# Triangular-inverse doubling levels in the RWKV chunk scan: two four-head groups merged into one eight-head pass, with PSUM banks and semaphore counts rearranged

A Trainium2 kernel in raw Bass, reviewed for correctness before it was run.

## The reference

~~~python
import jax, jax.numpy as jnp
from jax import lax
import numpy as np
D_MODEL = 1024
BATCH = 1
SEQ = 512
DEPTH = 1
DEC_BATCH = 8
DEC_SEQ = 1
PAST_LEN = 4096
PAGE_SIZE = 128
HEAD_DIM = 64
N_HEADS_TOTAL = D_MODEL // HEAD_DIM
N_ATT_HEADS = N_HEADS_TOTAL // 2
N_RWKV_HEADS = N_HEADS_TOTAL - N_ATT_HEADS
ATT_WIDTH = N_ATT_HEADS * HEAD_DIM
RWKV_WIDTH = N_RWKV_HEADS * HEAD_DIM
DIL_PATTERNS = ((128, 1), (512, 4), (2048, 16))
MAX_WIN = max(w for w, _ in DIL_PATTERNS)
Q_BLOCK = 128
DECAY_LORA = max(32, int(round(1.8 * D_MODEL ** 0.5 / 32.0)) * 32)
AAA_LORA = max(32, int(round(1.8 * D_MODEL ** 0.5 / 32.0)) * 32)
GATE_LORA = max(32, int(round(0.6 * D_MODEL ** 0.8 / 32.0)) * 32)
D_FF = 256 * int(round(8 * D_MODEL / 3 / 256))
CONV_W = 3
LN_EPS = 1e-5
GN_EPS = 64e-5
ALPHA = (2.0 * DEPTH) ** 0.25
BETA = (8.0 * DEPTH) ** -0.25
RW_SPLITS = (RWKV_WIDTH, 2 * RWKV_WIDTH, 3 * RWKV_WIDTH, 3 * RWKV_WIDTH + DECAY_LORA, 3 * RWKV_WIDTH + DECAY_LORA + AAA_LORA)
RW_COLS = 3 * RWKV_WIDTH + DECAY_LORA + AAA_LORA + GATE_LORA
IN_COLS = 3 * ATT_WIDTH + RW_COLS
kernel_name = 'hymba_dilated_alibi_rwkv7_convffn_deepnorm_step'
def layer_norm(x, g, b):
    xf = x.astype(jnp.float32)
    mu = jnp.mean(xf, -1, keepdims=True)
    xc = xf - mu
    var = jnp.mean(xc * xc, -1, keepdims=True)
    return (xc * lax.rsqrt(var + LN_EPS) * g + b).astype(x.dtype)
def alibi_slopes(n):
    return jnp.exp2(-8.0 * jnp.arange(1, n + 1, dtype=jnp.float32) / n)
def dilated_window_attention(q, k_all, v_all, prefix):
    B, T, H, Dh = q.shape
    slopes = alibi_slopes(H)
    scale = HEAD_DIM ** -0.5
    pad = ((0, 0), (MAX_WIN, 0), (0, 0), (0, 0))
    k_pad = jnp.pad(k_all, pad)
    v_pad = jnp.pad(v_all, pad)
    qb = Q_BLOCK if T % Q_BLOCK == 0 else T
    nb = T // qb
    q_blocks = q.reshape(B, nb, qb, H, Dh).transpose(1, 0, 2, 3, 4)
    starts = prefix + jnp.arange(nb, dtype=jnp.int32) * qb
    def one_block(args):
        q_blk, start = args
        pos = start + jnp.arange(qb, dtype=jnp.int32)
        lses, outs = [], []
        for win, dil in DIL_PATTERNS:
            dist = jnp.arange(win // dil + 1, dtype=jnp.int32) * dil
            idx = pos[:, None] - dist[None, :]
            kg = jnp.take(k_pad, idx + MAX_WIN, axis=1)
            vg = jnp.take(v_pad, idx + MAX_WIN, axis=1)
            s = jnp.einsum('bqhd,bqnhd->bhqn', q_blk, kg, preferred_element_type=jnp.float32) * scale
            s = s - slopes[:, None, None] * dist.astype(jnp.float32)
            s = jnp.where((idx >= 0)[None, None], s, -jnp.inf)
            lse = jax.nn.logsumexp(s, axis=-1)
            p = jnp.exp(s - lse[..., None])
            outs.append(jnp.einsum('bhqn,bqnhd->bqhd', p, vg.astype(jnp.float32)))
            lses.append(lse)
        lse_all = jnp.stack(lses)
        wts = jnp.exp(lse_all - jax.nn.logsumexp(lse_all, axis=0, keepdims=True))
        wts = jnp.transpose(wts, (0, 1, 3, 2))[..., None]
        return jnp.sum(wts * jnp.stack(outs), axis=0).astype(q.dtype)
    out = lax.map(one_block, (q_blocks, starts))
    return out.transpose(1, 0, 2, 3, 4).reshape(B, T, H, Dh)
def rwkv7_time_mix(rw, wkv0, w0, w_lora_up, a0, a_lora_up, g_lora_up, k_k, k_a, r_k, gn_w, gn_b):
    f32 = jnp.float32
    B, T, _ = rw.shape
    r, k, v, w_low, a_low, g_low = jnp.split(rw.astype(f32), RW_SPLITS, axis=-1)
    w_log = -jax.nn.softplus(-(w0 + jnp.tanh(w_low) @ w_lora_up)) - 0.5
    decay = jnp.exp(-jnp.exp(w_log))
    a = jax.nn.sigmoid(a0 + a_low @ a_lora_up)
    g = jax.nn.sigmoid(g_low) @ g_lora_up
    heads = lambda t: t.reshape(B, T, N_RWKV_HEADS, HEAD_DIM)
    kk = heads(k * k_k)
    kk = kk / jnp.maximum(jnp.linalg.norm(kk, axis=-1, keepdims=True), 1e-12)
    k = heads(k * (1.0 + (a - 1.0) * k_a))
    r, v, decay, a = heads(r), heads(v), heads(decay), heads(a)
    def step(S, inp):
        r_t, w_t, k_t, v_t, kk_t, a_t = inp
        sa = jnp.einsum('bhvk,bhk->bhv', S, -kk_t)
        S = S * w_t[:, :, None, :] + sa[..., None] * (kk_t * a_t)[:, :, None, :] + v_t[..., None] * k_t[:, :, None, :]
        return S, jnp.einsum('bhvk,bhk->bhv', S, r_t)
    xs = tuple(jnp.swapaxes(t, 0, 1) for t in (r, decay, k, v, kk, a))
    S_T, ys = lax.scan(step, wkv0.astype(f32), xs)
    y = jnp.swapaxes(ys, 0, 1)
    mu = jnp.mean(y, -1, keepdims=True)
    yc = y - mu
    y = yc * lax.rsqrt(jnp.mean(yc * yc, -1, keepdims=True) + GN_EPS)
    y = y.reshape(B, T, RWKV_WIDTH) * gn_w + gn_b
    bonus = jnp.sum(r * k * r_k, -1, keepdims=True) * v
    y = (y + bonus.reshape(B, T, RWKV_WIDTH)) * g
    return y, S_T
def token_mixer(x, x_prev_row, k_cache, v_cache, wkv0, w_in, mu_shift, w0, w_lora_up, a0, a_lora_up,
                g_lora_up, k_k, k_a, r_k, gn_w, gn_b, w_out):
    B, T, _ = x.shape
    x_ext = jnp.concatenate([x_prev_row[:, None, :].astype(x.dtype), x], axis=1)
    proj = x_ext @ w_in
    cur = proj[:, 1:]
    q = cur[..., :ATT_WIDTH].reshape(B, T, N_ATT_HEADS, HEAD_DIM)
    k = cur[..., ATT_WIDTH:2 * ATT_WIDTH].reshape(B, T, N_ATT_HEADS, HEAD_DIM)
    v = cur[..., 2 * ATT_WIDTH:3 * ATT_WIDTH].reshape(B, T, N_ATT_HEADS, HEAD_DIM)
    if k_cache is None:
        k_all, v_all, prefix = k, v, 0
    else:
        k_all = jnp.concatenate([k_cache.astype(k.dtype), k], axis=1)
        v_all = jnp.concatenate([v_cache.astype(v.dtype), v], axis=1)
        prefix = k_cache.shape[1]
    att = dilated_window_attention(q, k_all, v_all, prefix)
    rw_cur = cur[..., 3 * ATT_WIDTH:]
    rw_prev = proj[:, :-1, 3 * ATT_WIDTH:]
    rw = rw_cur + (rw_prev - rw_cur) * mu_shift
    y_rw, wkv_T = rwkv7_time_mix(rw, wkv0, w0, w_lora_up, a0, a_lora_up, g_lora_up, k_k, k_a, r_k, gn_w, gn_b)
    mixed = jnp.concatenate([att.reshape(B, T, ATT_WIDTH).astype(jnp.float32), y_rw], axis=-1)
    return mixed.astype(x.dtype) @ w_out, k, v, wkv_T.astype(x.dtype)
def conv_ffn(x, conv_prev, w_ffn_in, conv_w, conv_b, w_ffn_out):
    hu = x @ w_ffn_in
    gate_pre, up = hu[..., :D_FF], hu[..., D_FF:]
    ext = jnp.concatenate([conv_prev.astype(gate_pre.dtype), gate_pre], axis=1)
    c = lax.conv_general_dilated(ext, conv_w[:, None, :].astype(ext.dtype), window_strides=(1,), padding='VALID',
                                 dimension_numbers=('NWC', 'WIO', 'NWC'), feature_group_count=D_FF) + conv_b
    h = jax.nn.silu(c) * up
    return h @ w_ffn_out, ext[:, -(CONV_W - 1):]
def decoder_layer(x, x_prev_row, k_cache, v_cache, wkv0, conv_prev, w_in, mu_shift, w0, w_lora_up, a0,
                  a_lora_up, g_lora_up, k_k, k_a, r_k, gn_w, gn_b, w_out, ln1_g, ln1_b, w_ffn_in, conv_w,
                  conv_b, w_ffn_out, ln2_g, ln2_b):
    h, k_new, v_new, wkv_T = token_mixer(x, x_prev_row, k_cache, v_cache, wkv0, w_in, mu_shift, w0, w_lora_up,
                                         a0, a_lora_up, g_lora_up, k_k, k_a, r_k, gn_w, gn_b, w_out)
    x1 = layer_norm(ALPHA * x + h, ln1_g, ln1_b)
    f, conv_T = conv_ffn(x1, conv_prev, w_ffn_in, conv_w, conv_b, w_ffn_out)
    y = layer_norm(ALPHA * x1 + f, ln2_g, ln2_b)
    return y, k_new, v_new, x[:, -1, :], wkv_T, conv_T
def setup_inputs(seed: int = 0) -> dict:
    key = jax.random.key(seed)
    ks = jax.random.split(key, 32)
    f32 = jnp.float32
    nrm = lambda k, shape, s: s * jax.random.normal(k, shape, f32)
    wbuf = min(MAX_WIN, PAST_LEN)
    col_scale = np.ones((IN_COLS,), np.float32)
    col_scale[2 * ATT_WIDTH:3 * ATT_WIDTH] = BETA
    col_scale[3 * ATT_WIDTH + 2 * RWKV_WIDTH:3 * ATT_WIDTH + 3 * RWKV_WIDTH] = BETA
    L = DEPTH
    return {
        'x_prompt': nrm(ks[0], (BATCH, SEQ, D_MODEL), 1.0),
        'x_sample': nrm(ks[1], (DEC_BATCH, DEC_SEQ, D_MODEL), 1.0),
        'cache_k_win': nrm(ks[2], (L, DEC_BATCH, wbuf, N_ATT_HEADS, HEAD_DIM), 1.0),
        'cache_v_win': nrm(ks[3], (L, DEC_BATCH, wbuf, N_ATT_HEADS, HEAD_DIM), BETA),
        'state_shift': nrm(ks[4], (L, DEC_BATCH, D_MODEL), 1.0),
        'state_wkv': nrm(ks[5], (L, DEC_BATCH, N_RWKV_HEADS, HEAD_DIM, HEAD_DIM), 0.3),
        'state_conv': nrm(ks[6], (L, DEC_BATCH, CONV_W - 1, D_FF), BETA),
        'w_in': nrm(ks[7], (L, D_MODEL, IN_COLS), D_MODEL ** -0.5) * jnp.asarray(col_scale),
        'mu_shift': jax.random.uniform(ks[8], (L, RW_COLS), f32, 0.1, 0.9),
        'w0': jax.random.uniform(ks[9], (L, RWKV_WIDTH), f32, -6.0, -1.0),
        'w_lora_up': nrm(ks[10], (L, DECAY_LORA, RWKV_WIDTH), 0.1 * DECAY_LORA ** -0.5),
        'a0': nrm(ks[11], (L, RWKV_WIDTH), 0.1),
        'a_lora_up': nrm(ks[12], (L, AAA_LORA, RWKV_WIDTH), 0.5 * AAA_LORA ** -0.5),
        'g_lora_up': nrm(ks[13], (L, GATE_LORA, RWKV_WIDTH), GATE_LORA ** -0.5),
        'k_k': 0.85 + nrm(ks[14], (L, RWKV_WIDTH), 0.02),
        'k_a': 1.0 + nrm(ks[15], (L, RWKV_WIDTH), 0.02),
        'r_k': nrm(ks[16], (L, N_RWKV_HEADS, HEAD_DIM), 0.1),
        'gn_w': 1.0 + nrm(ks[17], (L, RWKV_WIDTH), 0.02),
        'gn_b': nrm(ks[18], (L, RWKV_WIDTH), 0.01),
        'w_out': nrm(ks[19], (L, D_MODEL, D_MODEL), BETA * D_MODEL ** -0.5),
        'ln1_g': 1.0 + nrm(ks[20], (L, D_MODEL), 0.02),
        'ln1_b': nrm(ks[21], (L, D_MODEL), 0.01),
        'w_ffn_in': nrm(ks[22], (L, D_MODEL, 2 * D_FF), BETA * D_MODEL ** -0.5),
        'conv_w': nrm(ks[23], (L, CONV_W, D_FF), CONV_W ** -0.5),
        'conv_b': nrm(ks[24], (L, D_FF), 0.01),
        'w_ffn_out': nrm(ks[25], (L, D_FF, D_MODEL), BETA * D_FF ** -0.5),
        'ln2_g': 1.0 + nrm(ks[26], (L, D_MODEL), 0.02),
        'ln2_b': nrm(ks[27], (L, D_MODEL), 0.01),
    }
def reference(x_prompt, x_sample, cache_k_win, cache_v_win, state_shift, state_wkv, state_conv, w_in, mu_shift,
              w0, w_lora_up, a0, a_lora_up, g_lora_up, k_k, k_a, r_k, gn_w, gn_b, w_out, ln1_g, ln1_b, w_ffn_in,
              conv_w, conv_b, w_ffn_out, ln2_g, ln2_b):
    hp, hs = x_prompt, x_sample
    Bp = hp.shape[0]
    kp_l, vp_l, ks_l, vs_l, sp_l, ss_l, wp_l, ws_l, cp_l, cs_l = [], [], [], [], [], [], [], [], [], []
    for l in range(DEPTH):
        lw = (w_in[l], mu_shift[l], w0[l], w_lora_up[l], a0[l], a_lora_up[l], g_lora_up[l], k_k[l], k_a[l],
              r_k[l], gn_w[l], gn_b[l], w_out[l], ln1_g[l], ln1_b[l], w_ffn_in[l], conv_w[l], conv_b[l],
              w_ffn_out[l], ln2_g[l], ln2_b[l])
        zero_row = jnp.zeros((Bp, D_MODEL), hp.dtype)
        zero_wkv = jnp.zeros((Bp, N_RWKV_HEADS, HEAD_DIM, HEAD_DIM), hp.dtype)
        zero_conv = jnp.zeros((Bp, CONV_W - 1, D_FF), hp.dtype)
        x_in_p = hp
        hp, kp, vp, sp, wp, cp = decoder_layer(x_in_p, zero_row, None, None, zero_wkv, zero_conv, *lw)
        hs, kn, vn, sn, wn, cn = decoder_layer(hs, state_shift[l], cache_k_win[l], cache_v_win[l], state_wkv[l],
                                               state_conv[l], *lw)
        n_keep = min(MAX_WIN, kp.shape[1])
        kp_l.append(kp[:, kp.shape[1] - n_keep:])
        vp_l.append(vp[:, vp.shape[1] - n_keep:])
        ks_l.append(kn)
        vs_l.append(vn)
        sp_l.append(sp)
        ss_l.append(sn)
        wp_l.append(wp)
        ws_l.append(wn)
        cp_l.append(cp)
        cs_l.append(cn)
    k_win_prompt = jnp.stack(kp_l)
    v_win_prompt = jnp.stack(vp_l)
    k_new_sample = jnp.stack(ks_l)
    v_new_sample = jnp.stack(vs_l)
    shift_prompt = jnp.stack(sp_l)
    shift_sample = jnp.stack(ss_l)
    wkv_prompt = jnp.stack(wp_l)
    wkv_sample = jnp.stack(ws_l)
    conv_prompt = jnp.stack(cp_l)
    conv_sample = jnp.stack(cs_l)
    return (hp, hs, k_win_prompt, v_win_prompt, k_new_sample, v_new_sample, shift_prompt, shift_sample,
            wkv_prompt, wkv_sample, conv_prompt, conv_sample)
_drawn_inputs = setup_inputs
def setup_inputs(seed=0):
    import zlib
    import numpy as np
    out = dict(_drawn_inputs(seed))
    spreads = {}
    factors = {'w_lora_up': 8.0,
     'k_k': 8.146,
     'gn_w': 26.909,
     'gn_b': 54.001,
     'ln1_g': 8.063,
     'ln1_b': 14.948,
     'conv_b': 31.032,
     'ln2_g': 7.63,
     'ln2_b': 17.294,
     'cache_k_win': 2.867,
     'r_k': 4.464}
    for name, (base, spread) in spreads.items():
        noise = np.random.default_rng([zlib.crc32(name.encode()), seed]).standard_normal(out[name].shape)
        drawn = base * np.exp(spread * noise) if base else spread * noise
        out[name] = __import__('jax').numpy.asarray(drawn.astype(out[name].dtype))
    for name, factor in factors.items():
        out[name] = (out[name] * factor).astype(out[name].dtype)
    return out
~~~

## The kernel before

This version passed the check below.

Parts that the change does not touch are left out, as marked.

~~~python
import math
from contextlib import ExitStack
import numpy as np
import concourse.bass as bass
from concourse import mybir
F32 = mybir.dt.float32
F32R = mybir.dt.float32r
ALU = mybir.AluOpType
ACT = mybir.ActivationFunctionType
AX = mybir.AxisListType.X
P = 128
D = 1024
T = 512
B = 8
HD = 64
H = 8
AW = H * HD
KT = D // P
FF = 2816
FT = FF // P
GL = 160
PAST = 2048
TB = T // P
CC = AW // P
XC = T + 2 * B
XH = XC // 2
TC = T + B
TH = TC // 2
ALPHA = 2.0 ** 0.25
LN_EPS = 1e-5
GN_EPS = 64e-5
DEC = math.exp(-0.5)
NEG = -1e30
N_ATT = 3 * CC
IN_ORDER = list(range(N_ATT)) + [24, 25, 26] + list(range(N_ATT, N_ATT + 3 * CC))
N_IN = len(IN_ORDER)
J_WA, J_G = 0, 1
J_KK, J_R, J_K, J_V = (3 + i * CC for i in range(4))
N_RW = N_IN - N_ATT
DOWN = [(0, 8), (8, 15), (15, 22)]
S_OUT = N_IN
S_FF = S_OUT + KT
S_DOWN = S_FF + 2 * FT
N_SLOTS = S_DOWN + 3 * KT
NPAR = N_RW + 7 * CC + 4 * KT + 4 * FT + 2 + 4
NSB = 3
NKV = 3
UNITS = TB * H
CH = 64
NCH = T // CH
NLEV = 6
C_MU = 0
C_W0 = C_MU + N_RW
C_A0 = C_W0 + CC
C_KK = C_A0 + CC
C_KA = C_KK + CC
C_RK = C_KA + CC
C_GW = C_RK + CC
C_GB = C_GW + CC
# ... lines 60 to 63 left out
C_CW = C_L2B + KT
C_CB = C_CW + 3 * FT
C_EPS = C_CB + FT
C_QUAD = C_EPS + 2
# ... lines 68 to 73 left out
def shape_constants():
# ... lines 75 to 103 left out
    c["sbias"] = np.tile(sb.reshape(H, NSB * P), (B, 1)).astype(np.float32)
# ... lines 105 to 108 left out
def layer(nc, a):
# ... lines 110 to 112 left out
    def sem(name):
        return perm.enter_context(nc.semaphore(name))
    def sb(stack, name, shape, dt=F32):
        return stack.enter_context(nc.sbuf_tensor(name, shape, dt))
    banks = perm.enter_context(nc.psum_tensor("banks", [P, 8, 512], F32))
# ... lines 118 to 210 left out
    GW = T + 2 + B + 3 * B
# ... lines 212 to 353 left out
    TICKS = UNITS + 2
    FIRST_TICK = N_ATT + 2
    PER_SLOT = 3
# ... lines 357 to 456 left out
    def _(pool):
        own = settled(pool)
        def w_low(s):
            n = plan[s][2]
            pool.wait_ge(w_hi_ready, s + 1)
            pool.tensor_tensor(w_lo[:, s % 2, 0:n * P], w_raw[:, s % 2, 0:n * P],
                               w_hi[:, s % 2, 0:n * P].bitcast(F32), ALU.subtract).then_inc(w_lo_ready, 1)
            own(w_lo_ready)
        pool.memset(pre[:, :, 0:1], 0.0).then_inc(pre_zero, 1)
# ... lines 466 to 494 left out
        step(swt[:, :, :], vals(ssa[:, 0, :]), keys(5), ALU.mult)
        step(swk, swk, swt[:, :, :], ALU.subtract)
        step(swt[:, :, :], vals(sval[:, :]), keys(2), ALU.mult)
        step(swk, swk, swt[:, :, :], ALU.add)
# ... lines 499 to 503 left out
        for c in range(0, KT, 2):
            pool.wait_ge(ln_hi, c + 1)
            pool.tensor_tensor(x1_lo[:, c, :], z[:, c, :], x1_hi[:, c, :].bitcast(F32), ALU.subtract)\
                .then_inc(ln_lo_even, 1)
            own(ln_lo_even)
# ... lines 509 to 511 left out
    def _(ac):
        own = settled(ac)
        def w_high(s):
            n = plan[s][2]
            ac.wait_ge(w_landed[s % 2], 16 * (s // 2 + 1))
            if s >= 2:
                ac.wait_ge(slot_used, s - 1)
            ac.activation(w_hi[:, s % 2, 0:n * P], w_raw[:, s % 2, 0:n * P], ACT.Copy).then_inc(w_hi_ready, 1)
            own(w_hi_ready)
        for k in range(KT):
            ac.dma_start(att[:, k, :], a["x"][:, k, :]).then_inc(x_landed[k], 16)
        w_high(0)
        for k in range(KT):
            ac.wait_ge(x_landed[k], 16)
            ac.activation(x_hi[:, k, :], att[:, k, :], ACT.Copy).then_inc(x_hi_ready, 1)
            own(x_hi_ready)
        def in_copy(o):
            ac.wait_ge(slot_used, done(o))
            ps = bank2(o)[:, :, 0:XH]
            if o < N_ATT:
                if o == 0:
                    ac.wait_ge(x_lo_ready, KT)
                ac.activation(att[:, o, :].rearrange("p (a b) -> p a b", a=2), ps, ACT.Copy).then_inc(in_copied, 1)
                own(in_copied)
            else:
                j = o - N_ATT
                if j >= 2:
                    ac.wait_ge(rw_ready, j - 1)
                ac.activation(pre[:, j % 2, 1:1 + XC].rearrange("p (a b) -> p a b", a=2), ps, ACT.Copy)\
                    .then_inc(in_copied, 1)
                own(in_copied)
        def v_tok_copy(tb):
            ac.wait_ge(v_tok_ps, tb + 1)
            ac.activation(vtok[:, tb, :], banks[:, 5, :], ACT.Copy).then_inc(v_tok, 1)
            own(v_tok)
        def att_exp(u):
# ... lines 548 to 552 left out
        def pt_copy(u):
            n = (u // H + 1) * P
            ac.wait_ge(a_probs_t, u + 1)
            if u >= 2:
                ac.wait_ge(a_pv, u - 1)
            ac.activation(pt[:, u % 2, 0:n], banks[:, 5, 0:n], ACT.Copy).then_inc(a_pt, 1)
            own(a_pt)
        def spread_copy(b):
            ac.wait_ge(s_qb, b + 1)
            if b >= 1:
                ac.wait_ge(s_prod, b)
            ac.activation(qs[:, :], banks[:, 7, :], ACT.Copy).then_inc(s_qs, 1)
            own(s_qs)
        def att_mix(q):
            ac.wait_ge(a_back, q + 1)
            ac.activation(mixa_hi[:, :, q * P:q * P + P], banks[:, 6, :].rearrange("p (c t) -> p c t", c=CC),
                          ACT.Copy).then_inc(a_mix_hi, 1)
            own(a_mix_hi)
        def att_tick(k):
# ... lines 572 to 577 left out
        def rows_copy(i):
            ac.wait_ge(s_rows_ps, i + 1)
            ac.activation(srow[:, i * AW:(i + 1) * AW], banks[0:B, 7, :], ACT.Copy).then_inc(s_rows, 1)
            own(s_rows)
        for s in range(N_IN + 1):
# ... lines 583 to 586 left out
            if s == FIRST_TICK - 1:
                for tb in range(TB):
                    v_tok_copy(tb)
                for i in range(3):
# ... lines 591 to 605 left out
        for c in range(CC):
            for i, (dst, bias) in enumerate(((yy, C_W0), (aa, C_A0))):
# ... lines 608 to 611 left out
                own(lora_out)
        for tb in range(TB):
            ac.wait_ge(vt_ps, tb + 1)
            ac.activation(vt[:, tb, :], banks[:, 6, :], ACT.Copy).then_inc(vt_done, 1)
            own(vt_done)
        ac.wait_ge(s_pback, 1)
        ac.activation(sprob[:, :, :], banks[:, 7, 0:NSB * B * H].rearrange("p (t n) -> p t n", t=NSB), ACT.Copy)\
            .then_inc(s_prob, 1)
        own(s_prob)
        for c in range(CC):
            ac.wait_ge(kk_in, c + 1)
            if c >= 1:
                ac.wait_ge(kk_ps, c)
            ac.activation(tmp[:, 0, :], rw[:, J_KK + c, :], ACT.Square).then_inc(kk_sq, 1)
            own(kk_sq)
            ac.wait_ge(kk_cl, c + 1)
            ac.activation(tmp[:, 1, :], tmp[:, 1, :], ACT.Sqrt).then_inc(kk_rt, 1)
            own(kk_rt)
        ac.wait_ge(ga_done, 6)
        ac.activation(gath[:, :, 1, :], gath[:, :, 1, :], ACT.Exp, scale=-DEC).then_inc(ga_exp, 1)
        own(ga_exp)
        def decays(c):
            ac.wait_ge(ends_in, c + 1)
            if c >= 2:
                ac.wait_ge(qb_done, 4 * (c - 1))
            for i, sign in enumerate((-DEC, DEC)):
                ac.activation(edec[:, c % 2, i, :, :], cum[:, c, :, :], ACT.Exp, scale=sign).then_inc(edec_done, 1)
                own(edec_done)
        decays(0)
        decays(1)
        ac.wait_ge(ga_ps, 1)
        ac.activation(sixr[:, :], banks[0:6 * B, 6, :], ACT.Copy).then_inc(ga_row, 1)
        own(ga_row)
        ac.wait_ge(s_sum, 1)
        ac.activation(mixa_hi[:, :, T:TC], banks[:, 7, 0:CC * B].rearrange("p (c b) -> p c b", c=CC), ACT.Copy)\
            .then_inc(s_mix_hi, 1)
        own(s_mix_hi)
        def x0_copy(n):
            for g in range(2):
                ac.wait_ge(x0_ps, 2 * n + g + 1)
                ac.activation(xx[:, 4 * g:4 * g + 4, 0, :],
                              banks[:, 4 + g, 0:256].rearrange("p (h s) -> p h s", h=4), ACT.Copy).then_inc(x0_done, 1)
                own(x0_done)
        def b1_copy(n):
            ac.wait_ge(b1_ps, n + 1)
            ac.activation(rhs2[:, :, HD:2 * HD], banks[:, 2, :].rearrange("p (h v) -> p h v", h=H), ACT.Copy)\
                .then_inc(b1_done, 1)
            own(b1_done)
        def wu_copy(n):
            for g in range(2):
                ac.wait_ge(wu_ps, 2 * n + g + 1)
                ac.activation(nwu[:, 4 * g:4 * g + 4, :], banks[:, 2 + g, :].rearrange("p (h v) -> p h v", h=4),
                              ACT.Copy, scale=-1.0).then_inc(wu_done, 1)
                own(wu_done)
        def ny_copy(n):
            ac.wait_ge(ny_ps, n + 1)
            for j in range(2):
                ac.activation(nv[:, j, :], banks[:, 2 + j, 0:256], ACT.Copy).then_inc(nv_done, 1)
                own(nv_done)
            for j in range(2):
                q = 2 * n + j
                ac.activation(yy[:, :, q * CH:(q + 1) * CH],
                              banks[:, 2 + j, 256:512].rearrange("p (c t) -> p c t", c=CC), ACT.Copy)\
                    .then_inc(y0_done, 1)
                own(y0_done)
        def token_copy(n):
            for i in range(3):
                ac.wait_ge(bt_ps, 3 * n + i + 1)
                src = banks[:, 6 + i % 2, :]
                if i < 2:
                    ac.activation((atok if i == 0 else ktok)[:, :], src, ACT.Copy).then_inc(bt_done, 1)
                else:
                    ac.activation(rhs2[:, :, 0:HD], src.rearrange("p (h k) -> p h k", h=H), ACT.Copy)\
                        .then_inc(bt_done, 1)
                own(bt_done)
# ... lines 687 to 693 left out
        for c in range(CC):
            ac.activation(rw[:, J_V + c, :], rw[:, J_V + c, :], ACT.Identity, bias=col(C_GB + c)).then_inc(vb_done, 1)
            own(vb_done)
        for n in range(TB):
            if n >= 1:
                b1_copy(n - 1)
                wu_copy(n - 1)
                ny_copy(n - 1)
            token_copy(n)
            if n + 1 < TB:
                x0_copy(n + 1)
        ac.wait_ge(y_rows_ps, 1)
        ac.activation(yy[:, :, T + 1:XC:2], banks[:, 4, 0:CC * B].rearrange("p (c b) -> p c b", c=CC), ACT.Copy)\
            .then_inc(y_dec, 1)
        own(y_dec)
        b1_copy(TB - 1)
        wu_copy(TB - 1)
        ny_copy(TB - 1)
        def gn_square(c):
            ac.wait_ge(gn_c, c + 1)
# ... lines 714 to 722 left out
        def gn_high(c):
            ac.wait_ge(gn_o, c + 1)
            ac.activation(mixb_hi[:, c, 0:T], yy[:, c, 0:T], ACT.Copy).then_inc(gn_hi, 1)
            own(gn_hi)
            ac.activation(mixb_hi[:, c, T:TC], yy[:, c, T + 1:XC:2], ACT.Copy).then_inc(gn_hi, 1)
            own(gn_hi)
        gn_square(0)
# ... lines 730 to 741 left out
        def norm_act(k):
# ... lines 743 to 753 left out
            if k == 0:
                for c in range(KT):
                    ac.wait_ge(ln_o, c + 1)
                    ac.activation(x1_hi[:, c, :], z[:, c, :], ACT.Copy).then_inc(ln_hi, 1)
                    own(ln_hi)
        norm_act(0)
        for f in range(FT):
# ... lines 761 to 763 left out
            if f >= 2:
                ac.wait_ge(cv_ready, f - 1)
                ac.wait_ge(tail_done, f - 1)
            ac.activation(gp[:, f % 2, 2:2 + TC].rearrange("p (a b) -> p a b", a=2), bank2(o)[:, :, 0:TH], ACT.Copy)\
                .then_inc(gp_ready, 1)
            own(gp_ready)
# ... lines 770 to 777 left out
            ac.wait_ge(hh_ready, f + 1)
            ac.activation(h_hi[:, f, :], hh[:, :], ACT.Copy).then_inc(h_hi_ready, 1)
            own(h_hi_ready)
        for s in range(S_DOWN + 2, N_SLOTS):
# ... lines 782 to 784 left out
    def _(ve):
# ... lines 786 to 795 left out
        for k in range(KT):
            ve.wait_ge(x_hi_ready, k + 1)
            tt(x_lo[:, k, :], att[:, k, :], x_hi[:, k, :].bitcast(F32), ALU.subtract).then_inc(x_lo_ready, 1)
            own(x_lo_ready)
        ve.wait_ge(const_landed, 16 * 12)
        ve.wait_ge(pre_zero, 1)
        def shift(j):
            ve.wait_ge(in_copied, N_ATT + j + 1)
            cur, prev = pre[:, j % 2, 1:1 + XC], pre[:, j % 2, 0:XC]
            out = rw[:, j + CC * (j >= J_KK), :]
            link(tt(out, prev, cur, ALU.subtract))
            stt(out, out, col(C_MU + j), cur, ALU.mult, ALU.add).then_inc(rw_ready, 1)
            own(rw_ready)
        def soft(u):
            q, h = divmod(u, H)
            n = (q + 1) * P
            off = T - n
# ... lines 813 to 822 left out
        def norm(q):
# ... lines 824 to 827 left out
            tt(onrm[:, :].rearrange("p (h d) -> p h d", d=HD), banks[:, 6, :].rearrange("p (h d) -> p h d", d=HD),
               rinv[:, q * H:(q + 1) * H].unsqueeze(2).broadcast_to([P, H, HD]), ALU.mult).then_inc(a_norm, 1)
            own(a_norm)
        def mix_lo(q):
            ve.wait_ge(a_mix_hi, q + 1)
            tt(mixa_lo[:, :, q * P:q * P + P], banks[:, 6, :].rearrange("p (c t) -> p c t", c=CC),
               mixa_hi[:, :, q * P:q * P + P].bitcast(F32), ALU.subtract).then_inc(a_mix_lo, 1)
            own(a_mix_lo)
        def att_tick(k):
# ... lines 837 to 876 left out
        for c in range(CC):
# ... lines 878 to 899 left out
            ve.wait_ge(bo_ps, c + 1)
            ve.wait_ge(vt_done, TB)
            tt(v.rearrange("p (a b) -> p a b", a=2), banks[:, 2 * (c % 2):2 * (c % 2) + 2, 0:XH],
               v.rearrange("p (a b) -> p a b", a=2), ALU.mult).then_inc(bo_done, 1)
# ... lines 904 to 911 left out
        for c in range(CC):
            x = cum[:, c, :, :]
            tt(x, x, refs[:, c, :].unsqueeze(2).broadcast_to([P, NCH, CH + 1]), ALU.subtract).then_inc(ends_in, 1)
            own(ends_in)
        link(tt(dec[:, :, 0:NCH - 1], cum[:, :, 1:NCH, 0], cum[:, :, 0:NCH - 1, CH], ALU.subtract))
        ve.tensor_scalar(dec[:, :, NCH - 1:NCH], cum[:, :, NCH - 1:NCH, CH], -1.0, None, ALU.mult).then_inc(ends_in, 1)
        own(ends_in)
        ve.wait_ge(s_mix_hi, 1)
        tt(mixa_lo[:, :, T:TC], banks[:, 7, 0:CC * B].rearrange("p (c b) -> p c b", c=CC),
           mixa_hi[:, :, T:TC].bitcast(F32), ALU.subtract).then_inc(s_mix_lo, 1)
        own(s_mix_lo)
        def transform(c):
            ve.wait_ge(edec_done, 2 * (c + 1))
            for j, x, e in ((J_KK, rw, edec[:, c % 2, 0, :, 0:CH]), (J_R, rw, edec[:, c % 2, 0, :, 1:CH + 1]),
                            (0, aa, edec[:, c % 2, 1, :, 1:CH + 1]), (J_K, rw, edec[:, c % 2, 1, :, 1:CH + 1])):
                x = x[:, j + c, 0:T].rearrange("p (n t) -> p n t", t=CH)
                tt(x, x, e, ALU.mult).then_inc(qb_done, 1)
                own(qb_done)
        eye = level[:, NLEV, :]
        def masked(n):
            for g in range(2):
                ve.wait_ge(sc_ps, 2 * n + g + 1)
                for p in range(2):
                    tt(ms[:, n % 2, 4 * g + p:4 * g + 4:2, :],
                       banks[:, 2 * g + p, :].rearrange("p (c s) -> p c s", c=2),
                       causal[:, :].unsqueeze(1).broadcast_to([P, 2, 4 * CH]), ALU.mult).then_inc(sc_done, 1)
                    own(sc_done)
                hs = slice(4 * g, 4 * g + 4)
                link(tt(pm[:, hs, :], ms[:, n % 2, hs, 0:CH], level[:, 0, :].unsqueeze(1).broadcast_to([P, 4, CH]),
                        ALU.mult))
                tt(xx[:, hs, 1, :], eye.unsqueeze(1).broadcast_to([P, 4, CH]), pm[:, hs, :], ALU.subtract)\
                    .then_inc(xt_done, 1)
                own(xt_done)
        def halves(n, l):
            for g in range(2):
                k = (NLEV - 1) * 2 * n + 2 * (l - 1) + g
                hs = slice(4 * g, 4 * g + 4)
                ve.wait_ge(p_ps, k + 1)
                tt(pm[:, hs, :], banks[:, 4 + g, 0:256].rearrange("p (h s) -> p h s", h=4),
                   level[:, l, :].unsqueeze(1).broadcast_to([P, 4, CH]), ALU.mult).then_inc(p_done, 1)
                own(p_done)
        def updates(n, l):
            for g in range(2):
                k = (NLEV - 1) * 2 * n + 2 * (l - 1) + g
                hs = slice(4 * g, 4 * g + 4)
                ve.wait_ge(d_ps, k + 1)
                if l < NLEV - 1:
                    x = xx[:, hs, :, :].rearrange("p h a s -> p (h a s)")
                    tt(x, x, banks[:, g, :], ALU.subtract).then_inc(d_done, 1)
                else:
                    tt(xf[:, hs, :], xx[:, hs, 1, :], banks[:, g, 0:256].rearrange("p (h s) -> p h s", h=4),
                       ALU.subtract).then_inc(d_done, 1)
                own(d_done)
        def transitions(n):
            ve.wait_ge(mr_ps, n + 1)
            for j in range(2):
                q = 2 * n + j
                tt(mt[:, j, :].rearrange("p (c k) -> p c k", c=CC),
                   banks[:, 6 + j, 0:256].rearrange("p (c k) -> p c k", c=CC),
                   eye.unsqueeze(1).broadcast_to([P, CC, CH]), ALU.add).then_inc(mr_done, 1)
                own(mr_done)
                r = rw[:, J_R:J_R + CC, q * CH:(q + 1) * CH]
                tt(r, r, banks[:, 6 + j, 256:512].rearrange("p (c t) -> p c t", c=CC), ALU.add).then_inc(mr_done, 1)
                own(mr_done)
        def chain_state(q):
            ve.wait_ge(nv_done, q + 1)
            new = nv[:, q % 2, :]
            if q >= 1:
                ve.wait_ge(ch_ps, q)
                link(tt(snew[:, :], nv[:, q % 2, :], banks[:, 2, 0:256], ALU.add))
                new = snew[:, :]
            tt(st[:, q + 1, :].rearrange("p (c v) -> p c v", c=CC), new.rearrange("p (c v) -> p c v", c=CC),
               dec[:, :, q].unsqueeze(2).broadcast_to([P, CC, HD]), ALU.mult).then_inc(st_done, 1)
            own(st_done)
        def add_y(n):
            ve.wait_ge(yi_ps, n + 1)
            ve.wait_ge(y0_done, 2 * n + 2)
            skip = CH if n == 0 else 0
            y = yy[:, :, n * P + skip:n * P + P]
            tt(y, y, banks[:, 3, :].rearrange("p (c t) -> p c t", c=CC)[:, :, skip:P], ALU.add).then_inc(yi_done, 1)
# ... lines 992 to 997 left out
        masked(0)
        for n in range(TB):
            for l in range(1, NLEV):
                halves(n, l)
                if n == 0 and l == 1:
# ... lines 1003 to 1014 left out
            if n >= 1:
                chain_state(2 * n - 1)
                add_y(n - 1)
            if n + 1 < TB:
                masked(n + 1)
        transitions(TB - 1)
        chain_state(NCH - 2)
        chain_state(NCH - 1)
        add_y(TB - 1)
        def gn_center(c):
            ve.wait_ge(gn_m, c + 1)
            y2 = yy[:, c, :].rearrange("p (a b) -> p a b", a=2)
            tt(y2, y2, banks[:, 4:6, 0:XH], ALU.subtract).then_inc(gn_c, 1)
            own(gn_c)
        def gn_scale(c):
# ... lines 1030 to 1037 left out
        def gn_low(c):
            ve.wait_ge(gn_hi, 2 * c + 2)
            link(tt(mixb_lo[:, c, 0:T], yy[:, c, 0:T], mixb_hi[:, c, 0:T].bitcast(F32), ALU.subtract))
            tt(mixb_lo[:, c, T:TC], yy[:, c, T + 1:XC:2], mixb_hi[:, c, T:TC].bitcast(F32), ALU.subtract)\
                .then_inc(gn_lo, 1)
            own(gn_lo)
# ... lines 1044 to 1057 left out
        def norm_dve(k):
            ve.wait_ge(ln_m, k + 1)
            for c in range(KT):
                z2 = z[:, c, :].rearrange("p (a b) -> p a b", a=2)
                tt(z2, z2, banks[:, 4:6, 0:TH], ALU.subtract).then_inc(ln_c, 1)
                own(ln_c)
            ve.wait_ge(ln_r, k + 1)
            link(ve.reciprocal(lrs[:, :], lsd[:, :]))
            g, b = (C_L1G, C_L1B) if k == 0 else (C_L2G, C_L2B)
            def odd_low(c):
                ve.wait_ge(ln_hi, c + 1)
                tt(x1_lo[:, c, :], z[:, c, :], x1_hi[:, c, :].bitcast(F32), ALU.subtract).then_inc(ln_lo_odd, 1)
                own(ln_lo_odd)
            for c in range(KT):
# ... lines 1072 to 1082 left out
        for f in range(FT):
# ... lines 1084 to 1090 left out
            link(ve.tensor_copy(tri[:, :, 0:2], cstate[:, f, :].rearrange("p (b e) -> p b e", e=2)))
            link(ve.tensor_copy(tri[:, :, 2:3], g[:, 2 + T:2 + TC].unsqueeze(2)))
            n = GW - 2
            ve.tensor_copy(tail[:, f, :], g[:, T:GW]).then_inc(tail_done, 1)
# ... lines 1095 to 1104 left out
            ve.wait_ge(h_hi_ready, f + 1)
            tt(h_lo[:, f, :], hh[:, :], h_hi[:, f, :].bitcast(F32), ALU.subtract).then_inc(h_lo_ready, 1)
            own(h_lo_ready)
        for c in range(KT):
# ... lines 1109 to 1111 left out
    def _(pe):
# ... lines 1113 to 1130 left out
        def tok_rows():
            pe.wait_ge(const_landed, 16 * 12)
            pe.wait_ge(in_copied, N_ATT)
            for tb in range(TB):
                if tb >= 1:
                    pe.wait_ge(v_tok, tb)
# ... lines 1137 to 1146 left out
        def scores(u):
            q, h = divmod(u, H)
            lo, n = 64 * (h % 2), (q + 1) * P
            if u >= 1:
# ... lines 1151 to 1153 left out
        def probs_t(u):
            pe.wait_ge(a_exp, u + 1)
            if u == 0:
                pe.wait_ge(v_tok, TB)
            else:
                pe.wait_ge(a_pt, u)
            for j in range(u // H + 1):
                ins = pe.transpose(banks[:, 5, j * P:(j + 1) * P], sw[:, u % 2, j * P:(j + 1) * P], ident[:, :])
            ins.then_inc(a_probs_t, 1)
        def values(u):
            q, h = divmod(u, H)
            pe.wait_ge(a_pt, u + 1)
            if h == 0 and q >= 1:
# ... lines 1167 to 1186 left out
        def spread_query(b):
            pe.wait_ge(s_rows, 3)
            if b >= 1:
                pe.wait_ge(s_qs, b)
            mm(banks[:, 7, :], ident[0:B, b:b + 1].broadcast_to([B, P]), srow[:, 0:AW]).then_inc(s_qb, 1)
        def x_part(k):
            pe.wait_ge(x_lo_ready, k + 1)
            return x_hi[:, k, :]
        for s in range(N_IN):
            steps = list(ticks(s))
            def beside(i):
                if i in (0, 3, 6) and i // 3 < len(steps):
                    att_tick(steps[i // 3])
                if i == 1 and decode_row(s) is not None:
                    spread_query(decode_row(s))
            product(s, x_part if s == 0 else lambda k: x_hi[:, k, :], lambda k: x_lo[:, k, :], XH,
                    lambda o: pe.wait_ge(in_copied, o - 1) if o >= 2 else None, beside)
            if s == FIRST_TICK - 1:
                tok_rows()
# ... lines 1206 to 1220 left out
        pe.wait_ge(rw_ready, N_RW)
        for tb in range(TB):
            if tb >= 1:
                pe.wait_ge(vt_done, tb)
# ... lines 1225 to 1251 left out
            if c >= 2:
                pe.wait_ge(bo_done, c - 1)
            for half in range(2):
                ins = mm(banks[:, 2 * (c % 2) + half, 0:XH], head_sum[:, :], tmp[:, 2, half * XH:(half + 1) * XH])
            ins.then_inc(bo_ps, 1)
            decode_values(2 * c)
            decode_values(2 * c + 1)
        pe.wait_ge(ga_done, 6)
        pe.wait_ge(ga_exp, 1)
        for c in range(CC):
            ins = pe.transpose(banks[0:6 * B, 6, c * P:(c + 1) * P], gath[:, c, :, :].rearrange("p q b -> p (q b)"),
                               ident[:, :])
        ins.then_inc(ga_ps, 1)
        pe.wait_ge(s_own, 2)
        for g in range(2):
            for c in range(CC):
                ins = mm(banks[:, 7, c * B + 4 * g:c * B + 4 * g + 4], sw[:, g, c * P:(c + 1) * P],
                         par[:, C_QUAD:C_QUAD + 4])
        ins.then_inc(s_sum, 1)
        def head(h):
            return 64 * (h % 2), h // 2, slice(h * HD, (h + 1) * HD)
        def rows(j):
            return slice(CH * j, CH * j + CH)
        def chunk_scores(n):
            pe.wait_ge(qb_done, 4 * CC)
            pe.wait_ge(bo_done, CC)
            if n >= 1:
                pe.wait_ge(d_done, 2 * (NLEV - 1) * n)
            for g in range(2):
                if g == 1 and n >= 2:
                    pe.wait_ge(st_done, 2 * n - 2)
                    pe.wait_ge(yi_done, n - 1)
                for c in (2 * g, 2 * g + 1):
                    for i, x in enumerate((aa[:, c, :], rw[:, J_K + c, :])):
                        for j in range(2):
                            tok = slice((2 * n + j) * CH, (2 * n + j + 1) * CH)
                            for p in range(2):
                                o = banks[rows(j), 2 * g + p, 256 * (c % 2) + 2 * CH * i:256 * (c % 2) + 2 * CH * (i + 1)]
                                ins = mm(o.rearrange("p (a t) -> p a t", a=2), x[rows(p), tok],
                                         rw[rows(p), J_KK + c:J_R + c + 1:CC, tok])
                ins.then_inc(sc_ps, 1)
            for g in range(2):
                pe.wait_ge(xt_done, 2 * n + g + 1)
                for i in range(4):
                    for j in range(2):
                        ins = mm(banks[rows(j), 4 + g, i * CH:(i + 1) * CH], xx[rows(j), 4 * g + i, 1, :],
                                 level[rows(j), NLEV, :])
                ins.then_inc(x0_ps, 1)
        def half_products(n, l):
            for g in range(2):
                k = (NLEV - 1) * 2 * n + 2 * (l - 1) + g
                if l == 1:
                    pe.wait_ge(x0_done, 2 * n + g + 1)
                else:
                    pe.wait_ge(d_done, k - 1)
                for i in range(4):
                    h = 4 * g + i
                    for j in range(2):
                        ins = mm(banks[rows(j), 4 + g, i * CH:(i + 1) * CH], ms[rows(j), n % 2, h, 0:CH],
                                 xx[rows(j), h, 0, :])
                ins.then_inc(p_ps, 1)
        def full_products(n, l):
            for g in range(2):
                k = (NLEV - 1) * 2 * n + 2 * (l - 1) + g
                pe.wait_ge(p_done, k + 1)
                for i in range(4):
                    h = 4 * g + i
                    for j in range(2):
                        if l == NLEV - 1:
                            ins = mm(banks[rows(j), g, i * CH:(i + 1) * CH], pm[rows(j), h, :], xx[rows(j), h, 1, :])
                        else:
                            o = banks[rows(j), g, 2 * i * CH:2 * (i + 1) * CH]
                            mm(o[:, 0:CH], xx[rows(j), h, 1, :], pm[rows(j), h, :])
                            ins = mm(o[:, CH:2 * CH], pm[rows(j), h, :], xx[rows(j), h, 1, :])
                ins.then_inc(d_ps, 1)
        def value_side(n):
            pe.wait_ge(sc_done, 4 * n + 4)
            for h in range(H):
                for j in range(2):
                    ins = mm(banks[rows(j), 2, h * HD:(h + 1) * HD], ms[rows(j), n % 2, h, 2 * CH:3 * CH],
                             vt[rows(j), n, h * HD:(h + 1) * HD])
            ins.then_inc(b1_ps, 1)
        def solved(n):
            pe.wait_ge(b1_done, n + 1)
            pe.wait_ge(bt_done, 3 * n + 3)
            pe.wait_ge(d_done, 2 * (NLEV - 1) * (n + 1))
            for g in range(2):
                for i in range(4):
                    for j in range(2):
                        ins = mm(banks[rows(j), 2 + g, i * P:(i + 1) * P], xf[rows(j), 4 * g + i, :],
                                 rhs2[rows(j), 4 * g + i, :])
                ins.then_inc(wu_ps, 1)
        def heads_by_chunk():
            return [(c, j, p, 2 * c + p) for c in range(CC) for j in range(2) for p in range(2)]
        def step_terms(n):
            pe.wait_ge(wu_done, 2 * n + 2)
            for c, j, p, h in heads_by_chunk():
                w = nwu[rows(j), h, 0:HD]
                mm(banks[rows(p), 6 + j, c * HD:(c + 1) * HD], w, atok[rows(j), h * HD:(h + 1) * HD])
                ins = mm(banks[rows(p), 6 + j, 256 + c * CH:256 + (c + 1) * CH], w, ms[rows(j), n % 2, h, CH:2 * CH])
            ins.then_inc(mr_ps, 1)
        def value_terms(n):
            for c, j, p, h in heads_by_chunk():
                u, v = nwu[rows(j), h, HD:2 * HD], vt[rows(j), n, h * HD:(h + 1) * HD]
                o = banks[rows(p), 2 + j, c * HD:(c + 1) * HD]
                mm(o, atok[rows(j), h * HD:(h + 1) * HD], u, True, False)
                mm(o, ktok[rows(j), h * HD:(h + 1) * HD], v, False, True)
                o = banks[rows(p), 2 + j, 256 + c * CH:256 + (c + 1) * CH]
                mm(o, u, ms[rows(j), n % 2, h, CH:2 * CH], True, False)
                ins = mm(o, v, ms[rows(j), n % 2, h, 3 * CH:4 * CH], False, True)
            ins.then_inc(ny_ps, 1)
        def chain_step(q):
            pe.wait_ge(st_done, q)
# ... lines 1365 to 1383 left out
        def to_tokens(n):
            if n == 0:
                pe.wait_ge(ga_row, 1)
                pe.wait_ge(s_mix_lo, 1)
            else:
                pe.wait_ge(mr_done, 4 * n)
            for i, x in enumerate((aa[:, 0:CC, :], rw[:, J_K:J_K + CC, :], rw[:, J_KK:J_KK + CC, :])):
                if i == 2:
                    pe.wait_ge(bt_done, 3 * n + 1)
                for c in range(CC):
                    ins = pe.transpose(banks[:, 6 + i % 2, c * P:(c + 1) * P], x[:, c, n * P:n * P + P], ident[:, :])
                ins.then_inc(bt_ps, 1)
        chunk_scores(0)
        for n in range(TB):
            for l in range(1, NLEV):
                half_products(n, l)
                if n >= 1 and l <= 4:
                    (value_side, solved, step_terms, value_terms)[l - 1](n - 1)
                if n >= 2 and l == 5:
                    chain_step(2 * n - 2)
                full_products(n, l)
            if n >= 1:
                chain_step(2 * n - 1)
                state_outputs(n - 1)
            to_tokens(n)
            if n + 1 < TB:
                chunk_scores(n + 1)
        pe.wait_ge(y_landed, 32)
        pe.wait_ge(d_done, 2 * (NLEV - 1) * TB)
        for c in range(CC):
            ins = pe.transpose(banks[:, 4, c * B:(c + 1) * B], yrow[:, c * P:(c + 1) * P], ident[0:B, 0:B])
        ins.then_inc(y_rows_ps, 1)
        pe.wait_ge(st_done, NCH - 2)
        pe.wait_ge(yi_done, TB - 1)
        for f in (value_side, solved, step_terms, value_terms):
            f(TB - 1)
        chain_step(NCH - 2)
        chain_step(NCH - 1)
        state_outputs(TB - 1)
        pe.wait_ge(y_pad, 1)
        pe.wait_ge(yi_done, TB)
        pe.wait_ge(y_dec, 1)
        def gn_mean(c):
            if c >= 1:
                pe.wait_ge(gn_c, c)
            for half in range(2):
                ins = mm(banks[:, 4 + half, 0:XH], head_mean[:, :], yy[:, c, half * XH:(half + 1) * XH])
            ins.then_inc(gn_m, 1)
        def gn_var(c):
            pe.wait_ge(gn_q, c + 1)
            if c >= 1:
                pe.wait_ge(gn_r, c)
            for half in range(2):
                ins = mm(banks[:, 6 + half, 0:XH], head_mean[:, :], sq[:, c % 2, half * XH:(half + 1) * XH])
            ins.then_inc(gn_v, 1)
        def gate(c):
            if c >= 2:
                pe.wait_ge(gn_o, c - 1)
            for half in range(2):
                o, hs = bank2(c)[:, half, 0:XH], slice(half * XH, (half + 1) * XH)
                mm(o, gate_up[:, 0, c * P:(c + 1) * P], rw[:, J_G, hs], True, False)
                ins = mm(o, gate_up[:, 1, c * P:(c + 1) * P], rw[:, J_G + 1, hs], False, True)
            ins.then_inc(gate_ps, 1)
        gn_mean(0)
# ... lines 1448 to 1469 left out
        def mixed_hi(k):
            if k >= CC:
                pe.wait_ge(gn_lo, k - CC + 1)
            return mixa_hi[:, k, :] if k < CC else mixb_hi[:, k - CC, :]
        for c in range(KT):
            product(S_OUT + c, mixed_hi,
                    lambda k: mixa_lo[:, k, :] if k < CC else mixb_lo[:, k - CC, :], TH,
                    lambda o: pe.wait_ge(*((z_ready, o - S_OUT - 1) if o - S_OUT >= 2 else (gn_o, CC))))
            if c >= 1:
                means(c - 1, c)
        means(KT - 1, KT)
        variances(0)
        def x1_part(k):
            pe.wait_ge(ln_lo_odd if k % 2 else ln_lo_even, k // 2 + 1)
            return x1_hi[:, k, :]
        def ffn_free(o):
            f, up = divmod(o - S_FF, 2)
            if f == 0:
                pe.wait_ge(z_ready, KT)
            else:
                pe.wait_ge(hh_ready if up else gp_ready, f)
        for s in range(S_FF, S_DOWN):
            product(s, x1_part if s == S_FF else lambda k: x1_hi[:, k, :], lambda k: x1_lo[:, k, :], TH, ffn_free)
        def h_part(k):
            pe.wait_ge(h_lo_ready, k + 1)
            return h_hi[:, k, :]
        def down_free(o):
            m = o - S_DOWN
            if m < 2:
                pe.wait_ge(hh_ready, FT)
                pe.wait_ge(gp_ready, FT)
            else:
                pe.wait_ge(z_ready, KT + m - 1)
        for m in range(KT):
            for i in range(len(DOWN)):
                product(S_DOWN + len(DOWN) * m + i, h_part if m == 0 else lambda k: h_hi[:, k, :],
                        lambda k: h_lo[:, k, :], TH, down_free)
            if m >= 1:
# ... lines 1508 to 1516 left out
def kernel(**inputs):
# ... lines 1518 to 1559 left out
    aps = {k: nc.dram_tensor(f"in_{k}", x.shape, F32, kind="ExternalInput").ap() for k, x in arrays.items()}
    for k, s in out_shapes.items():
        aps[k] = nc.dram_tensor(k, s, F32, kind="ExternalOutput").ap()
# ... lines 1563 to 1577 left out
~~~

## The change

The chunked RWKV-7 scan inverts eight heads' 64×64 triangular blocks by doubling, and ran each level as two groups of four heads with a separate semaphore handshake for each. The change handles all eight heads at once. The transposed start and the half products share bank 4, the full products fill banks 0 and 1, and each step needs one ScalarE copy or one VectorE instruction. Each of `x0_ps`, `x0_done`, `p_ps`, `p_done`, `d_ps` and `d_done` now rises once per step instead of twice, which saves fixed instruction cost and semaphore round trips.

~~~diff
--- before.py
+++ after.py
@@ -646,13 +646,12 @@
         ac.activation(mixa_hi[:, :, T:TC], banks[:, 7, 0:CC * B].rearrange("p (c b) -> p c b", c=CC), ACT.Copy)\
             .then_inc(s_mix_hi, 1)
         own(s_mix_hi)
         def x0_copy(n):
-            for g in range(2):
-                ac.wait_ge(x0_ps, 2 * n + g + 1)
-                ac.activation(xx[:, 4 * g:4 * g + 4, 0, :],
-                              banks[:, 4 + g, 0:256].rearrange("p (h s) -> p h s", h=4), ACT.Copy).then_inc(x0_done, 1)
-                own(x0_done)
+            ac.wait_ge(x0_ps, n + 1)
+            ac.activation(xx[:, :, 0, :], banks[:, 4, :].rearrange("p (h s) -> p h s", h=H), ACT.Copy)\
+                .then_inc(x0_done, 1)
+            own(x0_done)
         def b1_copy(n):
             ac.wait_ge(b1_ps, n + 1)
             ac.activation(rhs2[:, :, HD:2 * HD], banks[:, 2, :].rearrange("p (h v) -> p h v", h=H), ACT.Copy)\
                 .then_inc(b1_done, 1)
@@ -942,27 +941,22 @@
                 tt(xx[:, hs, 1, :], eye.unsqueeze(1).broadcast_to([P, 4, CH]), pm[:, hs, :], ALU.subtract)\
                     .then_inc(xt_done, 1)
                 own(xt_done)
         def halves(n, l):
-            for g in range(2):
-                k = (NLEV - 1) * 2 * n + 2 * (l - 1) + g
-                hs = slice(4 * g, 4 * g + 4)
-                ve.wait_ge(p_ps, k + 1)
-                tt(pm[:, hs, :], banks[:, 4 + g, 0:256].rearrange("p (h s) -> p h s", h=4),
-                   level[:, l, :].unsqueeze(1).broadcast_to([P, 4, CH]), ALU.mult).then_inc(p_done, 1)
-                own(p_done)
+            ve.wait_ge(p_ps, (NLEV - 1) * n + l)
+            tt(pm[:, :, :], banks[:, 4, :].rearrange("p (h s) -> p h s", h=H),
+               level[:, l, :].unsqueeze(1).broadcast_to([P, H, CH]), ALU.mult).then_inc(p_done, 1)
+            own(p_done)
         def updates(n, l):
-            for g in range(2):
-                k = (NLEV - 1) * 2 * n + 2 * (l - 1) + g
-                hs = slice(4 * g, 4 * g + 4)
-                ve.wait_ge(d_ps, k + 1)
-                if l < NLEV - 1:
-                    x = xx[:, hs, :, :].rearrange("p h a s -> p (h a s)")
-                    tt(x, x, banks[:, g, :], ALU.subtract).then_inc(d_done, 1)
-                else:
-                    tt(xf[:, hs, :], xx[:, hs, 1, :], banks[:, g, 0:256].rearrange("p (h s) -> p h s", h=4),
-                       ALU.subtract).then_inc(d_done, 1)
-                own(d_done)
+            ve.wait_ge(d_ps, (NLEV - 1) * n + l)
+            if l < NLEV - 1:
+                x = xx[:, :, :, :].rearrange("p h a s -> p (h a s)")
+                tt(x, x, banks[:, 0:2, :].rearrange("p b n -> p (b n)"), ALU.subtract).then_inc(d_done, 1)
+            else:
+                tt(xf[:, :, :].rearrange("p (b h) s -> p b h s", b=2),
+                   xx[:, :, 1, :].rearrange("p (b h) s -> p b h s", b=2),
+                   banks[:, 0:2, 0:256].rearrange("p b (h s) -> p b h s", h=4), ALU.subtract).then_inc(d_done, 1)
+            own(d_done)
         def transitions(n):
             ve.wait_ge(mr_ps, n + 1)
             for j in range(2):
                 q = 2 * n + j
@@ -1275,9 +1269,9 @@
         def chunk_scores(n):
             pe.wait_ge(qb_done, 4 * CC)
             pe.wait_ge(bo_done, CC)
             if n >= 1:
-                pe.wait_ge(d_done, 2 * (NLEV - 1) * n)
+                pe.wait_ge(d_done, (NLEV - 1) * n)
             for g in range(2):
                 if g == 1 and n >= 2:
                     pe.wait_ge(st_done, 2 * n - 2)
                     pe.wait_ge(yi_done, n - 1)
@@ -1293,38 +1287,32 @@
             for g in range(2):
                 pe.wait_ge(xt_done, 2 * n + g + 1)
                 for i in range(4):
                     for j in range(2):
-                        ins = mm(banks[rows(j), 4 + g, i * CH:(i + 1) * CH], xx[rows(j), 4 * g + i, 1, :],
+                        ins = mm(banks[rows(j), 4, (4 * g + i) * CH:(4 * g + i + 1) * CH], xx[rows(j), 4 * g + i, 1, :],
                                  level[rows(j), NLEV, :])
-                ins.then_inc(x0_ps, 1)
+            ins.then_inc(x0_ps, 1)
         def half_products(n, l):
-            for g in range(2):
-                k = (NLEV - 1) * 2 * n + 2 * (l - 1) + g
-                if l == 1:
-                    pe.wait_ge(x0_done, 2 * n + g + 1)
-                else:
-                    pe.wait_ge(d_done, k - 1)
-                for i in range(4):
-                    h = 4 * g + i
-                    for j in range(2):
-                        ins = mm(banks[rows(j), 4 + g, i * CH:(i + 1) * CH], ms[rows(j), n % 2, h, 0:CH],
-                                 xx[rows(j), h, 0, :])
-                ins.then_inc(p_ps, 1)
+            if l == 1:
+                pe.wait_ge(x0_done, n + 1)
+            else:
+                pe.wait_ge(d_done, (NLEV - 1) * n + l - 1)
+            for h in range(H):
+                for j in range(2):
+                    ins = mm(banks[rows(j), 4, h * CH:(h + 1) * CH], ms[rows(j), n % 2, h, 0:CH], xx[rows(j), h, 0, :])
+            ins.then_inc(p_ps, 1)
         def full_products(n, l):
-            for g in range(2):
-                k = (NLEV - 1) * 2 * n + 2 * (l - 1) + g
-                pe.wait_ge(p_done, k + 1)
-                for i in range(4):
-                    h = 4 * g + i
-                    for j in range(2):
-                        if l == NLEV - 1:
-                            ins = mm(banks[rows(j), g, i * CH:(i + 1) * CH], pm[rows(j), h, :], xx[rows(j), h, 1, :])
-                        else:
-                            o = banks[rows(j), g, 2 * i * CH:2 * (i + 1) * CH]
-                            mm(o[:, 0:CH], xx[rows(j), h, 1, :], pm[rows(j), h, :])
-                            ins = mm(o[:, CH:2 * CH], pm[rows(j), h, :], xx[rows(j), h, 1, :])
-                ins.then_inc(d_ps, 1)
+            pe.wait_ge(p_done, (NLEV - 1) * n + l)
+            for h in range(H):
+                g, i = divmod(h, 4)
+                for j in range(2):
+                    if l == NLEV - 1:
+                        ins = mm(banks[rows(j), g, i * CH:(i + 1) * CH], pm[rows(j), h, :], xx[rows(j), h, 1, :])
+                    else:
+                        o = banks[rows(j), g, 2 * i * CH:2 * (i + 1) * CH]
+                        mm(o[:, 0:CH], xx[rows(j), h, 1, :], pm[rows(j), h, :])
+                        ins = mm(o[:, CH:2 * CH], pm[rows(j), h, :], xx[rows(j), h, 1, :])
+            ins.then_inc(d_ps, 1)
         def value_side(n):
             pe.wait_ge(sc_done, 4 * n + 4)
             for h in range(H):
                 for j in range(2):
@@ -1333,9 +1321,9 @@
             ins.then_inc(b1_ps, 1)
         def solved(n):
             pe.wait_ge(b1_done, n + 1)
             pe.wait_ge(bt_done, 3 * n + 3)
-            pe.wait_ge(d_done, 2 * (NLEV - 1) * (n + 1))
+            pe.wait_ge(d_done, (NLEV - 1) * (n + 1))
             for g in range(2):
                 for i in range(4):
                     for j in range(2):
                         ins = mm(banks[rows(j), 2 + g, i * P:(i + 1) * P], xf[rows(j), 4 * g + i, :],
@@ -1408,9 +1396,9 @@
             to_tokens(n)
             if n + 1 < TB:
                 chunk_scores(n + 1)
         pe.wait_ge(y_landed, 32)
-        pe.wait_ge(d_done, 2 * (NLEV - 1) * TB)
+        pe.wait_ge(d_done, (NLEV - 1) * TB)
         for c in range(CC):
             ins = pe.transpose(banks[:, 4, c * B:(c + 1) * B], yrow[:, c * P:(c + 1) * P], ident[0:B, 0:B])
         ins.then_inc(y_rows_ps, 1)
         pe.wait_ge(st_done, NCH - 2)
~~~

## The check

The check is the build for the chip, then a run in the instruction-level simulator with its race detector on. The run must end, and the outputs must be finite and agree with the reference within bounds. The ways it can end:

A. it passes
B. a data race: two accesses to the same memory (SBUF, PSUM or DRAM) that nothing orders, a PSUM bank conflict among them
C. a semaphore race: a wait that different increments can meet, or an increment or clear that is not ordered with a wait and can change what the wait sees
D. deadlock or hang: instructions wait on each other for ever, whether the build finds the cycle, the simulator stops, or the run times out
E. NaN or inf turns up in an output or on the way
F. wrong values: finite, but they differ from the reference by more than the check allows
G. a read of memory that was never written or still holds another tile's data, or an access out of bounds
H. the build refuses the kernel: no space, an operand or instruction that the hardware rules do not allow, or a check of the builder such as low-precision accumulation
I. the chip stops the program with an error

## The review, before the run

**Counts.** NLEV-1 = 5 and TB = 4.
- `p_ps`, `p_done`, `d_ps` and `d_done` now rise 5 times per trip. `x0_ps` and `x0_done` rise once per trip.
- `halves` waits `p_ps >= 5n+l`, `full_products` waits `p_done >= 5n+l`, and `updates` waits `d_ps >= 5n+l`.
- `half_products` waits `x0_done >= n+1` at l = 1 and `d_done >= 5n+l-1` after that.
- The other visible `d_done` waits were rescaled: `chunk_scores` to 5n, `solved` to 5(n+1), and the wait before the `yrow` transposes to 20.
- `ins.then_inc(x0_ps, 1)` now stands outside the g loop, so it fires once.
- `sc_ps`, `sc_done` and `xt_done` keep their per-group counts, and their users are unchanged.
- Each increment on ScalarE and VectorE that the change touches still has exactly one `own(...)`.

**Bank 4.**
- It holds 8·64 = 512 fp32 columns, exactly one bank.
- The order is x0 products, `x0_copy`, half products, `halves`, then the next half products.
- `half_products(n,1)` overwrites x0 only after `x0_done >= n+1`, and that single copy reads all eight heads.
- At l > 1, PE has already passed `p_done` for l-1 in `full_products`, and then waits `d_done`.
- The x0 products of trip n come after `d_done >= 5n`, which follows the last `halves` of trip n-1.
- The `yrow` transposes wait for 20. The group-norm means wait for `y_dec`.

**Banks 0 and 1.**
- `full_products(n,1)` follows both `xt_done` waits, so `masked(n)` has finished reading.
- Later levels follow `d_done >= 5n+l-1`. `chunk_scores(n+1)` waits 5(n+1).
- The wide VectorE read of both banks has no PE writer beside it. After level 5, PE moves to the chain and state work and to `to_tokens` in 6/7; it returns to banks 0 and 1 only after `d_done`.

**`xx`, `pm`, `xf`.**
- `updates` rewrites `xx` only after the last matmul of `full_products`. Matmuls finish in program order.
- `halves` rewrites `pm` only after a `p_ps` that follows the previous full products.
- `solved(n-1)` reads `xf` at l = 2 of trip n. `updates(n,5)` overwrites it after a later `d_ps`.
- `x0_copy` writes half 0 after both `xt_done` waits, so it does not overlap `masked`.

**Deadlock.** Engine program order is unchanged. Each merged wait equals the old second-group wait, and the work it needs comes earlier on the other engine. PE needs nothing from VectorE inside `half_products` beyond the previous level.

**Layout.**
- Bank g, column 2·i·64 flattens to 512g+128i = 128h, which matches `xx` flattened as (h a s), 1024 elements on both sides.
- At the last level, bank g column 64i pairs with head 4g+i through `p b h s`.
- All columns read were written in that step. Every matmul here stands alone with default start flags, so clearing written-bits in the shared bank loses no partial sum. The two j tiles write different partition quadrants.

**Instruction forms.**
- The level-5 subtract has partition plus three free dimensions. The Trainium skill's page on DVE scalar operands and state gives the `s3s3d3_tt` layout three 3-D patterns, and partitions are carried apart, so it fits.
- Two-bank VectorE reads already exist, as in `banks[:, 4:6, 0:XH]`.
- Each `tt` has one PSUM input.

**Numerics.** The same fp32 products and subtractions are made per element.

**Least trust.** The omitted lines deserve it: the rest of `chain_step`, `state_outputs`, and the lines of the VectorE loop after `halves`. A stale doubled `d_done` count there would hang the run. Their visible neighbours use `st_done`, `mr_done`, `yi_done` and `nv_done`, so this looks unlikely. The four-dimensional operands of the level-5 subtract come next.

Chances: A 0.90, B 0.02, C 0.01, D 0.02, E 0.01, F 0.01, G 0.01, H 0.02, I 0.00.

Forecast: A.

## The result

The version passed the check. It also gave the right result on a Trainium2 chip.

## Which parts matter

Each of these was run through the same check:

- the change without its part at lines 650 to 654 (from `for g in range(2):`) of the kernel before: read memory that it had not written, or went out of bounds ("RuntimeError: Attempt to read data for sbuf tensor xx (id: 59) accessed memory that's potentially conflicting with /   - pt (line 116, ")
- the change without its part at lines 946 to 964 (from `for g in range(2):`) of the kernel before: deadlocked ("DeadlockException: Deadlock detected! / simulate(): machine quiescent with 47 timeline(s) still parked — deadlock: /   core 0 I-1523: parked on SemWait { wait: SyncWait { sync_type: semaphore, id: 193, ant_name: Some("bt_ps"), wait_mode: sem_ge_imm, wait_value: Some(1), wait_reg: None }, receive_overhead_ns: 8 }")
- the change without its part at lines 1297 to 1326 (from `ins = mm(banks[rows(j), 4 + g, i * CH:(i + 1) * CH], xx[rows(j), 4 * g`) of the kernel before: deadlocked ("DeadlockException: Deadlock detected! / simulate(): machine quiescent with 43 timeline(s) still parked — deadlock: /   core 0 I-1523: parked on SemWait { wait: SyncWait { sync_type: semaphore, id: 193, ant_name: Some("bt_ps"), wait_mode: sem_ge_imm, wait_value: Some(1), wait_reg: None }, receive_overhead_ns: 8 }")

## Why

**Producers and consumers count in the same unit.** All six semaphores now rise once per step: five times per trip for `p_ps`, `p_done`, `d_ps` and `d_done`, and once for `x0_ps` and `x0_done`. The waits follow, for example `pe.wait_ge(p_done, (NLEV - 1) * n + l)`. The three runs with a part put back show what a mixed unit does. The traces below are worked out from the code.

- **Old `x0_copy` kept.** In trip 0 its first group passes `x0_ps >= 1`, copies heads 0 to 3 and raises `x0_done` to 1. Its second group wants `x0_ps >= 2`, which trip 0 no longer supplies. The merged `half_products(0, 1)` waits for `x0_done >= 1`, passes, and reads `xx[rows(j), h, 0, :]` for all eight heads. Heads 4 to 7 were not copied. The tool refuses a read of `xx` whose bytes conflict with `pt`.

- **Old `halves` and `updates` kept.** On VectorE, the second group of `halves(0, 1)` stands before `updates(0, 1)` and waits for `p_ps >= 2`. On TensorE, `half_products(0, 1)` raises `p_ps` to 1. `full_products(0, 1)` passes on the first group's `p_done`, and `half_products(0, 2)` then waits for `d_done >= 1` before it can raise `p_ps` again. Each waits for the other. The printed waiter on `bt_ps >= 1` is `token_copy(0)` on ScalarE, held up because `to_tokens(0)` comes after all five levels.

- **Old TensorE products kept.** On ScalarE, `token_copy(0)` stands before `x0_copy(1)`. On TensorE, `half_products(0, 1)` stands before `to_tokens(0)`. The merged `x0_copy(0)` raises `x0_done` only to 1, so the second group of `half_products(0, 1)` waits for 2, which only `x0_copy(1)` gives. `token_copy(0)` waits for `bt_ps`, which only `to_tokens(0)` gives. Here the printed wait is part of the cycle.

**The rescaled `d_done` waits.** Had `chunk_scores` kept `2 * (NLEV - 1) * n`, TensorE would wait before trip 1 for 10 while trip 0 gives 5. VectorE, next in `masked(1)`, would wait for `sc_ps >= 3`, which comes after that TensorE wait. That is a hang (not run).

**Bank 4 carries two uses.** Eight heads of 64 fp32 columns fill its 512 columns. The x0 products are read by one copy before `pe.wait_ge(x0_done, n + 1)` lets the half products overwrite them. Each later level waits for `d_done`, which on VectorE follows the `halves` that read the bank. The next trip's x0 products come after `d_done >= 5n`. If `then_inc(x0_ps, 1)` had stayed inside the group loop, `x0_copy(0)` could read bank 4 while TensorE still wrote its right half (not run).

**Banks 0 and 1 are read in one instruction.** `ins.then_inc(d_ps, 1)` sits on the last of all eight heads' products, and matmuls finish in program order. In the printed code, TensorE writes these banks again only after `d_done`.

**Head order.** At levels 1 to 4, bank g column 128i flattens to 512g + 128i = 128h, which is the order of `xx` as (h a s). At level 5 only the first 256 columns of each bank are used, so that subtract keeps the bank as its own dimension. Flattening whole banks there would not pair the heads (not run).

**Not settled.** No run isolates the rescaled waits in `chunk_scores`, in `solved` and before the `yrow` transposes. None shows how much time the merge saves. The left-out lines, the definition of `mm` among them, are covered only by the passing whole.

## On a chip

The Trainium skill's PSUM page says that two engines on one bank and quadrant at once raise an error or corrupt data on silicon, and that written-bits persist from earlier kernels; a simulator pass alone is not a run on silicon. Here the version also gave the right result on a Trainium2 chip, which closes the question for that run. Nothing shown says how often it was repeated.

## The review in hindsight

The forecast was right. The deciding step was recounting every semaphore in the new unit and finding that "Each merged wait equals the old second-group wait", together with the check that bank 4 is drained by one full-width copy before it is overwritten. The flattening 512g+128i = 128h, and the separate treatment of level 5, closed the layout question.

There is one small flaw and one gap. "Every matmul here stands alone with default start flags" was stated as seen, but the definition of `mm` is in lines left out. The code shows only that the accumulating products in `value_terms` pass explicit `True, False` and `False, True` arguments while these products pass none, so it was an inference.

The only failure named for a stale count was a hang, which is right for a `d_done` wait left too high. The run with the old `x0_copy` shows the other outcome: a half-merged handshake let TensorE through early, onto `xx` bytes that had not been written.

## What to carry to other kernels

When two group handshakes are merged into one, recount every producer and every waiter of each semaphore in the new unit, across all engines. A mismatch can go either way: a count that is too high hung two of these runs, and a merged wait met by half the work let a reader reach bytes not yet written for it in the other. When a deadlock message names one parked wait, trace the engines in code order, since the named wait may only stand downstream of the cycle.
